# Earlier stores of the prompt keys and values during the projections, and a split clearing of the sample-attention spread buffer

A Trainium2 kernel in raw Bass, reviewed for correctness before it was run.

## The reference

~~~python
import math
import jax, jax.numpy as jnp
from jax import lax
import numpy as np
D_MODEL = 1024
BATCH = 1
SEQ = 512
DEPTH = 1
DEC_BATCH = 8
DEC_SEQ = 8
PAST_LEN = 2048
PAGE_SIZE = 128
M_HEADS = 4
M_HEAD_DIM = 128
M_WIDTH = M_HEADS * M_HEAD_DIM
M_CHUNK = 64
CONV_WIDTH = 4
QK_WIDTH = 2 * M_WIDTH
A_HEADS = 4
A_HEAD_DIM = 128
A_GROUP_WIDTH = A_HEADS * A_HEAD_DIM
WINDOWS = (128, 512, 2048)
DILATIONS = (1, 4, 16)
N_GROUPS = 3
A_OUT_WIDTH = A_GROUP_WIDTH
IN_SPLITS = (QK_WIDTH, M_WIDTH, M_WIDTH, M_HEADS, M_HEADS) + (A_GROUP_WIDTH,) * (3 * N_GROUPS) + (D_MODEL, D_MODEL)
D_IN = sum(IN_SPLITS)
P_HEADS = 8
P_QDIM = 256
P_HALF = P_QDIM // 2
P_NKEYS = 128
P_EXPERTS = P_NKEYS * P_NKEYS
P_TOPK = 16
P_TOKEN_BLOCK = 256
RMS_EPS = 1e-6
kernel_name = 'hybrid_mlstm_dilated_attn_peer_step'
def _rmsnorm(x, g):
    x32 = x.astype(jnp.float32)
    y = x32 * lax.rsqrt(jnp.mean(x32 * x32, axis=-1, keepdims=True) + RMS_EPS)
    return (y * g.astype(jnp.float32)).astype(x.dtype)
def _softmax_lse(s):
    m = jnp.max(s, axis=-1, keepdims=True)
    e = jnp.exp(s - m)
    l = jnp.sum(e, axis=-1, keepdims=True)
    return e / l, (m + jnp.log(l))[..., 0]
def _causal_conv(u, state, w, b):
    L = u.shape[1]
    uu = jnp.concatenate([state.astype(u.dtype), u], axis=1)
    out = b + w[0] * uu[:, 0:L]
    for j in range(1, CONV_WIDTH):
        out = out + w[j] * uu[:, j:j + L]
    return out, uu[:, L:]
def _mlstm_chunkwise(q, k, v, ipre, logf, C0, n0, m0):
    B, H, L, _ = q.shape
    lc = math.gcd(L, M_CHUNK)
    nc = L // lc
    def chunks(t):
        return jnp.moveaxis(t.reshape(t.shape[:2] + (nc, lc) + t.shape[3:]), 2, 0)
    causal = jnp.tril(jnp.ones((lc, lc), dtype=bool))
    def step(carry, inp):
        C, n, m = carry
        qc, kc, vc, ic, fc = inp
        b = jnp.cumsum(fc, axis=-1)
        dmat = b[..., :, None] - b[..., None, :] + ic[..., None, :]
        dmat = jnp.where(causal, dmat, -jnp.inf)
        inter = b + m[..., None]
        mt = jnp.maximum(inter, jnp.max(dmat, axis=-1))
        w_in = jnp.exp(dmat - mt[..., None])
        w_prev = jnp.exp(inter - mt)
        s = jnp.einsum('bhtd,bhsd->bhts', qc, kc) * w_in
        num = jnp.einsum('bhts,bhsv->bhtv', s, vc) + w_prev[..., None] * jnp.einsum('bhtk,bhkv->bhtv', qc, C)
        den = jnp.sum(s, axis=-1) + w_prev * jnp.einsum('bhtk,bhk->bht', qc, n)
        h = num / jnp.maximum(jnp.abs(den), jnp.exp(-mt))[..., None]
        m_new = mt[..., -1]
        w_end = jnp.exp(b[..., -1:] - b + ic - m_new[..., None])
        decay = jnp.exp(b[..., -1] + m - m_new)
        C_new = decay[..., None, None] * C + jnp.einsum('bhs,bhsk,bhsv->bhkv', w_end, kc, vc)
        n_new = decay[..., None] * n + jnp.einsum('bhs,bhsk->bhk', w_end, kc)
        return (C_new, n_new, m_new), h
    (C, n, m), hs = lax.scan(step, (C0, n0, m0),
                             (chunks(q), chunks(k), chunks(v), chunks(ipre), chunks(logf)))
    h = jnp.moveaxis(hs, 0, 2).reshape(B, H, L, v.shape[-1])
    return h, C, n, m
def _band_dilated_attn(q, k, v, window, dil):
    B, S, H, hd = q.shape
    nw = window // dil
    ls = S // dil
    blk = min(nw, ls)
    nb = -(-ls // blk)
    lp = nb * blk
    def sub(t, front):
        t = t.astype(jnp.float32).reshape(B, ls, dil, H, hd)
        return jnp.pad(t, ((0, 0), (front, lp - ls), (0, 0), (0, 0), (0, 0)))
    qs = sub(q, 0).reshape(B, nb, blk, dil, H, hd)
    ks = sub(k, blk).reshape(B, nb + 1, blk, dil, H, hd)
    vs = sub(v, blk).reshape(B, nb + 1, blk, dil, H, hd)
    kb = jnp.concatenate([ks[:, :-1], ks[:, 1:]], axis=2)
    vb = jnp.concatenate([vs[:, :-1], vs[:, 1:]], axis=2)
    s = jnp.einsum('bnqrhd,bnkrhd->bnrhqk', qs, kb) * (hd ** -0.5)
    qi = jnp.arange(blk)[:, None] + blk
    ki = jnp.arange(2 * blk)[None, :]
    dist = qi - ki
    kpos = jnp.arange(nb)[:, None, None] * blk + ki[None] - blk
    mask = (dist >= 0) & (dist <= nw) & (kpos >= 0)
    s = jnp.where(mask[None, :, None, None], s, -jnp.inf)
    p, lse = _softmax_lse(s)
    o = jnp.einsum('bnrhqk,bnkrhd->bnqrhd', p, vb)
    o = o.reshape(B, lp, dil, H, hd)[:, :ls].reshape(B, S, H, hd)
    lse = lse.transpose(0, 1, 4, 2, 3).reshape(B, lp, dil, H)[:, :ls].reshape(B, S, H)
    return o, lse
def _gathered_dilated_attn(q, k, v, buf, window, dil):
    T = q.shape[1]
    Wb = buf.shape[1]
    nw = window // dil
    ek = jnp.concatenate([buf[:, :, 0].astype(k.dtype), k], axis=1)
    ev = jnp.concatenate([buf[:, :, 1].astype(v.dtype), v], axis=1)
    idx = Wb + jnp.arange(T)[:, None] - dil * jnp.arange(nw + 1)[None, :]
    valid = idx >= 0
    idx = jnp.maximum(idx, 0)
    kg = ek[:, idx].astype(jnp.float32)
    vg = ev[:, idx].astype(jnp.float32)
    s = jnp.einsum('bthd,btjhd->bthj', q.astype(jnp.float32), kg) * (q.shape[-1] ** -0.5)
    s = jnp.where(valid[None, :, None, :], s, -jnp.inf)
    p, lse = _softmax_lse(s)
    o = jnp.einsum('bthj,btjhd->bthd', p, vg)
    new_buf = jnp.stack([ek[:, -Wb:], ev[:, -Wb:]], axis=2)
    return o, lse, new_buf
def _peer(h, wq, k1, k2, u, v):
    T = h.shape[0]
    blk = math.gcd(T, P_TOKEN_BLOCK)
    def one_block(hb):
        q = (hb @ wq).reshape(blk, P_HEADS, P_QDIM).astype(jnp.float32)
        s1 = jnp.einsum('thd,nd->thn', q[..., :P_HALF], k1.astype(jnp.float32))
        s2 = jnp.einsum('thd,nd->thn', q[..., P_HALF:], k2.astype(jnp.float32))
        v1, i1 = lax.top_k(s1, P_TOPK)
        v2, i2 = lax.top_k(s2, P_TOPK)
        cand = (v1[..., :, None] + v2[..., None, :]).reshape(blk, P_HEADS, P_TOPK * P_TOPK)
        cidx = (i1[..., :, None] * P_NKEYS + i2[..., None, :]).reshape(blk, P_HEADS, P_TOPK * P_TOPK)
        sc, pos = lax.top_k(cand, P_TOPK)
        eidx = jnp.take_along_axis(cidx, pos, axis=-1)
        g = jax.nn.softmax(sc, axis=-1)
        act = jax.nn.gelu(jnp.einsum('td,thkd->thk', hb, u[eidx]).astype(jnp.float32), approximate=False)
        return jnp.einsum('thk,thkd->td', (g * act).astype(hb.dtype), v[eidx])
    out = lax.map(one_block, h.reshape(T // blk, blk, h.shape[-1]))
    return out.reshape(T, h.shape[-1])
def _layer(x, c, state, prm):
    B, L, _ = x.shape
    dt = x.dtype
    f32 = jnp.float32
    prompt = state is None
    if prompt:
        bufs = (None,) * N_GROUPS
        C0 = jnp.zeros((B, M_HEADS, M_HEAD_DIM, M_HEAD_DIM), f32)
        n0 = jnp.zeros((B, M_HEADS, M_HEAD_DIM), f32)
        m0 = jnp.zeros((B, M_HEADS), f32)
        conv_s = jnp.zeros((B, CONV_WIDTH - 1, QK_WIDTH), dt)
    else:
        bufs = state[:N_GROUPS]
        C0 = state[3].astype(f32)
        n0 = state[4].astype(f32)
        m0 = state[5].astype(f32)
        conv_s = state[6]
    mod = (jax.nn.silu(c) @ prm['w_ada'] + prm['b_ada'])[:, None, :]
    sh1, sc1, ga1, sh2, sc2, ga2 = jnp.split(mod, 6, axis=-1)
    h = _rmsnorm(x, prm['g_pre1']) * (1 + sc1) + sh1
    split_points = np.cumsum(IN_SPLITS)[:-1].tolist()
    parts = jnp.split(h @ prm['w_in'], split_points, axis=-1)
    qk, conv_new = _causal_conv(parts[0], conv_s, prm['conv_w'], prm['conv_b'])
    qk = jax.nn.silu(qk)
    def heads(t):
        return t.reshape(B, L, M_HEADS, M_HEAD_DIM).transpose(0, 2, 1, 3).astype(f32)
    qm = heads(qk[..., :M_WIDTH])
    km = heads(qk[..., M_WIDTH:]) * (M_HEAD_DIM ** -0.5)
    vm = heads(parts[1])
    ipre = (parts[3] + prm['b_igate']).astype(f32).transpose(0, 2, 1)
    logf = jax.nn.log_sigmoid((parts[4] + prm['b_fgate']).astype(f32)).transpose(0, 2, 1)
    hm, C1, n1, m1 = _mlstm_chunkwise(qm, km, vm, ipre, logf, C0, n0, m0)
    hm = hm.transpose(0, 2, 1, 3) * jax.nn.sigmoid(parts[2].astype(f32)).reshape(B, L, M_HEADS, M_HEAD_DIM)
    hm = hm * lax.rsqrt(jnp.mean(hm * hm, axis=-1, keepdims=True) + RMS_EPS)
    hm = (hm.reshape(B, L, M_WIDTH) * prm['mh_norm_g'].astype(f32)).astype(dt)
    branch_a = hm @ prm['w_a']
    outs, lses, new_bufs = [], [], []
    for g in range(N_GROUPS):
        qa, ka, va = (t.reshape(B, L, A_HEADS, A_HEAD_DIM) for t in parts[5 + 3 * g:8 + 3 * g])
        if prompt:
            o, lse = _band_dilated_attn(qa, ka, va, WINDOWS[g], DILATIONS[g])
            keep = min(WINDOWS[g], L)
            nbuf = jnp.stack([ka[:, L - keep:], va[:, L - keep:]], axis=2)
        else:
            o, lse, nbuf = _gathered_dilated_attn(qa, ka, va, bufs[g], WINDOWS[g], DILATIONS[g])
        outs.append(o)
        lses.append(lse)
        new_bufs.append(nbuf)
    wgt = jax.nn.softmax(jnp.stack(lses), axis=0)
    oa = jnp.einsum('gblh,gblhd->blhd', wgt, jnp.stack(outs)).reshape(B, L, A_OUT_WIDTH).astype(dt)
    branch_b = oa @ prm['w_b']
    merged = jax.nn.sigmoid(parts[14]) * branch_a + jax.nn.sigmoid(parts[15]) * branch_b
    x = x + ga1 * _rmsnorm(merged @ prm['w_out'], prm['g_post1'])
    h2 = _rmsnorm(x, prm['g_pre2']) * (1 + sc2) + sh2
    f = _peer(h2.reshape(B * L, D_MODEL), prm['peer_wq'], prm['peer_k1'], prm['peer_k2'],
              prm['peer_u'], prm['peer_v']).reshape(B, L, D_MODEL)
    x = x + ga2 * _rmsnorm(f, prm['g_post2'])
    return x, (new_bufs[0], new_bufs[1], new_bufs[2], C1, n1, m1, conv_new)
def setup_inputs(seed: int = 0) -> dict:
    key = jax.random.key(seed)
    ks = jax.random.split(key, 40)
    f32 = jnp.float32
    def nrm(k, shape, scale):
        return jax.random.normal(k, shape, f32) * scale
    def gain(k, shape):
        return 1.0 + 0.02 * jax.random.normal(k, shape, f32)
    D = D_MODEL
    inp = {}
    inp['x_prompt'] = nrm(ks[0], (BATCH, SEQ, D), 1.0)
    inp['x_sample'] = nrm(ks[1], (DEC_BATCH, DEC_SEQ, D), 1.0)
    for g in range(N_GROUPS):
        inp['cache_win%d_kv' % g] = nrm(ks[2 + g], (DEPTH, DEC_BATCH, min(WINDOWS[g], PAST_LEN), 2, A_HEADS, A_HEAD_DIM), 1.0)
    inp['state_mlstm_C'] = nrm(ks[5], (DEPTH, DEC_BATCH, M_HEADS, M_HEAD_DIM, M_HEAD_DIM), 0.1)
    inp['state_mlstm_n'] = nrm(ks[6], (DEPTH, DEC_BATCH, M_HEADS, M_HEAD_DIM), 0.5)
    inp['state_mlstm_m'] = jax.random.uniform(ks[7], (DEPTH, DEC_BATCH, M_HEADS), f32, 0.0, 2.0)
    inp['state_conv'] = nrm(ks[8], (DEPTH, DEC_BATCH, CONV_WIDTH - 1, QK_WIDTH), 1.0)
    inp['c_prompt'] = nrm(ks[9], (BATCH, D), 1.0)
    inp['c_sample'] = nrm(ks[10], (DEC_BATCH, D), 1.0)
    inp['w_ada'] = nrm(ks[11], (DEPTH, D, 6 * D), 0.5 * D ** -0.5)
    inp['b_ada'] = nrm(ks[12], (DEPTH, 6 * D), 0.02)
    inp['g_pre1'] = gain(ks[13], (DEPTH, D))
    inp['g_post1'] = gain(ks[14], (DEPTH, D))
    inp['g_pre2'] = gain(ks[15], (DEPTH, D))
    inp['g_post2'] = gain(ks[16], (DEPTH, D))
    inp['w_in'] = nrm(ks[17], (DEPTH, D, D_IN), D ** -0.5)
    inp['conv_w'] = nrm(ks[18], (DEPTH, CONV_WIDTH, QK_WIDTH), CONV_WIDTH ** -0.5)
    inp['conv_b'] = nrm(ks[19], (DEPTH, QK_WIDTH), 0.02)
    inp['b_igate'] = nrm(ks[20], (DEPTH, M_HEADS), 0.1)
    inp['b_fgate'] = jnp.linspace(3.0, 6.0, M_HEADS, dtype=f32)[None] + nrm(ks[21], (DEPTH, M_HEADS), 0.1)
    inp['mh_norm_g'] = gain(ks[22], (DEPTH, M_WIDTH))
    inp['w_a'] = nrm(ks[23], (DEPTH, M_WIDTH, D), M_WIDTH ** -0.5)
    inp['w_b'] = nrm(ks[24], (DEPTH, A_OUT_WIDTH, D), A_OUT_WIDTH ** -0.5)
    inp['w_out'] = nrm(ks[25], (DEPTH, D, D), D ** -0.5)
    inp['peer_wq'] = nrm(ks[26], (DEPTH, D, P_HEADS * P_QDIM), D ** -0.5)
    inp['peer_k1'] = nrm(ks[27], (DEPTH, P_NKEYS, P_HALF), P_HALF ** -0.5)
    inp['peer_k2'] = nrm(ks[28], (DEPTH, P_NKEYS, P_HALF), P_HALF ** -0.5)
    inp['peer_u'] = nrm(ks[29], (DEPTH, P_EXPERTS, D), D ** -0.5)
    inp['peer_v'] = nrm(ks[30], (DEPTH, P_EXPERTS, D), (P_HEADS * P_TOPK) ** -0.5)
    return inp
def reference(x_prompt, x_sample, cache_win0_kv, cache_win1_kv, cache_win2_kv,
              state_mlstm_C, state_mlstm_n, state_mlstm_m, state_conv,
              c_prompt, c_sample, w_ada, b_ada, g_pre1, g_post1, g_pre2, g_post2,
              w_in, conv_w, conv_b, b_igate, b_fgate, mh_norm_g, w_a, w_b, w_out,
              peer_wq, peer_k1, peer_k2, peer_u, peer_v):
    yp, ys = x_prompt, x_sample
    new_p, new_s = [], []
    for layer in range(DEPTH):
        prm = {
            'w_ada': w_ada[layer], 'b_ada': b_ada[layer],
            'g_pre1': g_pre1[layer], 'g_post1': g_post1[layer],
            'g_pre2': g_pre2[layer], 'g_post2': g_post2[layer],
            'w_in': w_in[layer], 'conv_w': conv_w[layer], 'conv_b': conv_b[layer],
            'b_igate': b_igate[layer], 'b_fgate': b_fgate[layer], 'mh_norm_g': mh_norm_g[layer],
            'w_a': w_a[layer], 'w_b': w_b[layer], 'w_out': w_out[layer],
            'peer_wq': peer_wq[layer], 'peer_k1': peer_k1[layer], 'peer_k2': peer_k2[layer],
            'peer_u': peer_u[layer], 'peer_v': peer_v[layer],
        }
        yp, sp = _layer(yp, c_prompt, None, prm)
        ys, ss = _layer(ys, c_sample, (cache_win0_kv[layer], cache_win1_kv[layer], cache_win2_kv[layer],
                                       state_mlstm_C[layer], state_mlstm_n[layer], state_mlstm_m[layer],
                                       state_conv[layer]), prm)
        new_p.append(sp)
        new_s.append(ss)
    win0_p, win1_p, win2_p, C_p, n_p, m_p, conv_p = (jnp.stack(z) for z in zip(*new_p))
    win0_s, win1_s, win2_s, C_s, n_s, m_s, conv_s = (jnp.stack(z) for z in zip(*new_s))
    return (yp, ys, win0_p, win1_p, win2_p, C_p, n_p, m_p, conv_p,
            win0_s, win1_s, win2_s, C_s, n_s, m_s, conv_s)
_drawn_inputs = setup_inputs
def setup_inputs(seed=0):
    import zlib
    import numpy as np
    out = dict(_drawn_inputs(seed))
    spreads = {}
    factors = {}
    for name, (base, spread) in spreads.items():
        noise = np.random.default_rng([zlib.crc32(name.encode()), seed]).standard_normal(out[name].shape)
        drawn = base * np.exp(spread * noise) if base else spread * noise
        out[name] = __import__('jax').numpy.asarray(drawn.astype(out[name].dtype))
    for name, factor in factors.items():
        out[name] = (out[name] * factor).astype(out[name].dtype)
    return out
~~~

## The kernel before

This version passed the check below.

Parts that the change does not touch are left out, as marked.

~~~python
from contextlib import ExitStack
import numpy as np
import concourse.bass as bass
from concourse import mybir
F32 = mybir.dt.float32
U32 = mybir.dt.uint32
ALU = mybir.AluOpType
ACT = mybir.ActivationFunctionType
AX = mybir.AxisListType.X
P = 128
D = 1024
KD = D // P
SEQ = 512
PT = SEQ // P
NS, LS = 8, 8
TS = NS * LS
T = SEQ + TS
TH = T // 2
H = 4
G = 3
WINDOWS = (128, 512, 2048)
DILATIONS = (1, 4, 16)
RES = (1, 4, 8)
CW = 4
PH = 8
TOPK = 16
NKEYS = 128
SLOTS = PH * TOPK
EPS = 1e-6
SCALE = float(P) ** -0.5
NEG = -1e30
NC = NS + 1
CHUNK = 512
WITH = P + 1
STEP = P + 2
NR = 3
NCH = PT + 1
# ... lines 38 to 43 left out
HALF = SEQ // 2
NATIVE = HALF + P
# ... lines 46 to 56 left out
NKMAX = max(sum(n for _, _, n, _ in key_cols(i)) for i in range(PT))
def constants():
# ... lines 59 to 88 left out
    return {
        "c_ident": f(np.eye(P)), "c_masks": f(masks), "c_smask": f(smask.reshape(P, -1)),
        "c_tri": f(tri), "c_stri": f(stri), "c_carry": f(np.tile(carry, (H, 1))),
        "c_restart": f(np.tile(restart, (H, 1))), "c_sel": f(sel.reshape(H, H * P)),
        "c_block": f((seq[:, None] == np.arange(NS)[None, :])),
        "c_fold": f(np.tile(np.eye(TS), (P // TS, 1))),
        "c_fold9": f(np.tile(np.eye(32)[:, :NC], (4, 1))),
        "c_iota": f(np.tile(np.arange(TOPK), (P, 1))),
# ... lines 97 to 124 left out
class FirstInput:
    FIRST = 3
    STAT, ROOT, PIECE, FOLD = 0, 2, 6, 7
    QUARTER = T // 4
    PAIRS = KD // 2
    def __init__(self, nc, k, d, ctx, at_pieces, at_small):
        self.k, self.d = k, d
        sb = lambda n, s: ctx.enter_context(nc.sbuf_tensor(n, s, F32))
# ... lines 133 to 147 left out
        (self.s_c, self.s_const, self.s_cs, self.s_silu, self.s_ones, self.s_eps, self.s_sqa, self.s_sqd, self.s_stat, self.s_rt,
         self.s_rs, self.s_bc, self.s_mean_a, self.s_mean_d, self.s_mm, self.s_part, self.s_fold, self.s_scale, self.s_scaled,
         self.s_prompt, self.s_sample, self.s_chain) = (
            k.sem("ada_" + n) for n in ("c", "const", "cs", "silu", "ones", "eps", "square_act", "square_dve", "sums", "root",
                                        "inverse", "spread", "mean_act", "mean_dve", "mm", "part", "fold", "scale", "scaled",
                                        "prompt", "sample", "chain"))
    def load(self, sp, w):
        d, half = self.d, KD // 2
        sp.dma_start(self.cT[:], d["cT"]).then_inc(self.s_c, 16)
# ... lines 157 to 177 left out
    def sums(self, pe):
        Q = self.QUARTER
        pe.wait_ge(self.s_ones, 2)
        for at, (c, done) in enumerate(((0, self.s_sqa), (2, self.s_sqd), (4, self.s_sqa), (6, self.s_sqd))):
            pe.wait_ge(done, at // 2 + 1)
            for cc in (c, c + 1):
                for j in range(4):
# ... lines 185 to 187 left out
    def spread(self, pe):
        Q = self.QUARTER
# ... lines 190 to 248 left out
class LateModulation:
    CHUNKS = 4 * D // CHUNK
    SLOTS = 1
    BANK = 7
    def __init__(self, nc, k, d, ctx):
        sb = lambda n, s: ctx.enter_context(nc.sbuf_tensor(n, s, F32, side="right"))
# ... lines 255 to 259 left out
        self.s_mm, self.s_in, self.s_taken, self.s_rows, self.s_out = (
            k.sem("late_" + n) for n in ("mm", "in", "taken", "rows", "out"))
    def load(self, sp, chunks):
        for w in chunks:
            if w >= self.SLOTS:
                sp.wait_ge(self.s_mm, w - self.SLOTS + 1)
            sp.dma_start(self.ring[:, w % self.SLOTS], self.d["w_ada"][w]).then_inc(
                self.ready[w % self.SLOTS], 16)
    def load_rows(self, sp):
        sp.dma_start(self.bias[:], self.d["b_late"]).then_inc(self.s_in, 16)
        sp.dma_start(self.gain[:], self.d["g_late"]).then_inc(self.s_in, 16)
    def product(self, pe, w):
        pe.wait_ge(self.ready[w % self.SLOTS], 16 * (w // self.SLOTS + 1))
        if w >= 4:
            pe.wait_ge(self.s_taken, w // 4)
# ... lines 275 to 299 left out
def weight_ring(nc, k, name, ctx, slots, side=None):
    ring = Shared()
    ring.w = ctx.enter_context(nc.sbuf_tensor(name + "_ring", [P, slots, KD, CHUNK], F32, side=side))
    ring.ready = [k.sem(f"{name}_w_ready{r}") for r in range(slots)]
    ring.slots, ring.loaded = slots, 0
    return ring
def attention_projections(nc, k, d, a, held, late, first):
    jobs = []
    for n in range(2 * G):
        def take(act, j, halves, n=n):
            row = a.qk[:, H * n + j, :]
            if n == 1:
                act.activation(row[:, 0:TH], halves[0], ACT.Copy)
# ... lines 313 to 324 left out
    for n, (kind, _, _) in enumerate(jobs):
        units += [(n, j) for j in range(CHUNK // P if kind == "feature" else NCH)]
    last_unit = {}
    for u, (n, _) in enumerate(units):
        last_unit[n] = u
    folded = [u for u, (n, j) in enumerate(units) if jobs[n][0] == "token" and j == PT]
    ps, hT = k.ps, k.hT
    def banks(u):
        return (4, 5) if u == 2 else (u % 2, 2 + u % 2)
    wring, ready, slots = held.w, held.ready, held.slots
    s_mm, s_ev, s_half, s_whole = (k.sem(f"ap_{n}") for n in ("mm", "taken", "half", "whole"))
    with nc.Block() as block:
        @block.gpsimd
        def _(pool):
            first.fill(pool)
            for u in range(len(units) - 3):
                pool.wait_ge(s_mm, u + 1)
                for _ in range(1 + u % 2):
                    dst, src = k.rolls.pop()
                    pool.dma_start(dst, src).then_inc(k.s_roll, 16)
        @block.sync
        def _(sp):
            first.load(sp, wring[:, 0])
            for n in range(1, slots):
                sp.dma_start(wring[:, n], jobs[n][1]).then_inc(ready[n], 16)
            a.masks.load(sp)
            late.load(sp, range(1))
            late.load_rows(sp)
            for n in range(slots, len(jobs)):
                sp.wait_ge(s_mm, last_unit[n - slots] + 1)
                late.load(sp, range(n - slots + 1, n - slots + 2))
                sp.dma_start(wring[:, n % slots], jobs[n][1]).then_inc(ready[n % slots], 16)
            late.load(sp, range(len(jobs) - slots + 1, late.CHUNKS))
            late.store(sp)
        @block.tensor
        def _(pe):
            def feature(u, j, w, c):
                on = dict(start=c == 0, stop=c == KD - 1)
                left, right = banks(u)
                pe.matmul(ps[:, left, 0:TH], w[:, c, j * P:(j + 1) * P], hT[:, c, 0:TH], **on)
                return pe.matmul(ps[:, right, 0:TH], w[:, c, j * P:(j + 1) * P], hT[:, c, TH:T], **on)
            first.sums(pe)
            pe.wait_ge(first.s_cs, 1)
            pe.wait_ge(first.s_silu, 1)
            first.piece(pe, 0)
            first.spread(pe)
            pe.wait_ge(first.s_const, 48)
            first.folded(pe, 0)
            for c in range(KD):
                if c + 1 < KD:
                    first.piece(pe, c + 1)
                pe.wait_ge(first.qk_ready[c // 2], 16)
                pe.wait_ge(first.s_prompt, c + 1)
                pe.wait_ge(first.s_sample, c + 1)
                for u in range(first.FIRST):
                    mm = feature(u, u, wring[:, 0], c)
# ... lines 381 to 384 left out
            for u in range(first.FIRST, len(units)):
                n, j = units[u]
                if j == 0:
                    pe.wait_ge(ready[n % slots], 16 * (n // slots + (n % slots > 0)))
                pe.wait_ge(s_ev, u - 1)
                w = wring[:, n % slots]
                if u in folded:
                    for c in range(KD // 2):
# ... lines 393 to 410 left out
        def _(dve):
            chain = Chain(dve, first.s_chain)
            dve.memset(k.cs[:], 0.0).then_inc(first.s_cs, 1)
            first.squares_dve(dve, 0)
# ... lines 415 to 443 left out
        def _(act):
# ... lines 445 to 462 left out
            for u, (n, j) in enumerate(units):
                if u in folded:
                    act.wait_ge(s_whole, folded.index(u) + 1)
                    act.wait_ge(s_ev, u)
                    act.sem_inc(s_ev, 1)
                    continue
# ... lines 469 to 472 left out
                else:
                    r = tile_rows(j)
                    ins = jobs[n][2](act, j, r, ps[0:r, u % 2, :])
                ins.then_inc(s_ev, 1)
class Masks:
    def __init__(self, nc, k, d, ctx):
        self.d = d
        self.tile = ctx.enter_context(nc.sbuf_tensor("pa_masks", [P, 2 * NATIVE + 2 * HALF], F32))
        self.loaded = k.sem("pa_masks")
    def load(self, sp):
        sp.dma_start(self.tile[:], self.d["c_masks"]).then_inc(self.loaded, 16)
    def of(self, i, g, n):
        end = (1 + parity_of(i)[0]) * NATIVE if g == 0 else 2 * NATIVE + g * HALF
        return self.tile[:, end - n:end]
class MlstmProjections:
    SLOTS = 2
    BANK = 6
    WIDE = CHUNK // 2
    def __init__(self, nc, k, d, m, ctx):
        self.k, self.m = k, m
        self.ring = ctx.enter_context(nc.sbuf_tensor("mp_ring", [P, self.SLOTS, KD, self.WIDE], F32))
# ... lines 494 to 498 left out
        for load in range(self.loads):
            self.pieces += [(load, j) for j in range(4 if load < 4 else NCH)]
            self.last.append(len(self.pieces))
        self.done_pe = self.done_act = 0
    def load(self, sp, loads):
        for n in loads:
            if n >= self.SLOTS:
                sp.wait_ge(self.s_mm, self.last[n - self.SLOTS])
            sp.dma_start(self.ring[:, n % self.SLOTS], self.weights[n]).then_inc(self.ready[n % self.SLOTS], 16)
    def product(self, pe, count):
        for u in range(self.done_pe, self.done_pe + count):
            n, j = self.pieces[u]
            if j == 0:
                pe.wait_ge(self.ready[n % self.SLOTS], 16 * (n // self.SLOTS + 1))
            if u >= 2:
                pe.wait_ge(self.s_taken, u - 1)
            w, hT, bank = self.ring[:, n % self.SLOTS], self.k.hT, self.BANK + u % 2
            for c in range(KD):
                on = dict(start=c == 0, stop=c == KD - 1)
# ... lines 518 to 534 left out
                else:
                    act.activation(m.raw[:, b, CW - 1 + TH:CW - 1 + SEQ], res[:, 0:SEQ - TH], ACT.Copy)
                    out = m.rawS[:, b].rearrange("p (s l) -> p s l", s=NS)[:, :, CW - 1:CW - 1 + LS]
                    ins = act.activation(out, res[:, SEQ - TH:TH].rearrange("p (s l) -> p s l", s=NS), ACT.Copy)
            else:
                r, first = tile_rows(j), n % 2 * H // 2
                ins = act.activation(m.v[0:r, j, first:first + H // 2, 0:P],
                                     res[0:r, 0:self.WIDE].rearrange("p (h n) -> p h n", n=P), ACT.Copy)
            ins.then_inc(self.s_taken, 1)
        self.done_act += count
def prompt_attention(nc, k, d, a, m):
    steps = [(i, h) for i in range(PT) for h in range(H)]
    N = len(steps)
    with ExitStack() as ctx:
        sb = lambda n, s, dt=F32: ctx.enter_context(nc.sbuf_tensor(n, s, dt))
        prob = placed(nc, "pa_prob", [P, 2, NKMAX], k.keep)
        probT = placed(nc, "pa_probT", [P, 2, NKMAX], k.keep + 8 * NKMAX)
        mx = sb("pa_mx", [P, N, 4])
        nb = sb("pa_nb", [P, N])
        den = sb("pa_den", [P, N])
        rden = sb("pa_rden", [P, N])
        s_s, s_max, s_exp, s_norm, s_t, s_te, s_pv, s_o, s_chain, s_kv = (
            k.sem("pa_" + n) for n in ("scores", "max", "exp", "norm", "turned", "turned_taken", "pv",
                                       "out", "chain", "kv"))
        ps = k.ps
        flat = ps[:, 3:6, :].rearrange("p b n -> p (b n)")
        pv = ps[:, 5, CHUNK - P:]
        mp = MlstmProjections(nc, k, d, m, ctx)
        first_pieces = [1] * 10 + [0] * 6
        with nc.Block() as block:
            @block.sync
            def _(sp):
                mp.load(sp, range(mp.SLOTS))
                for g in range(G):
                    mp.load(sp, range(mp.SLOTS + g, mp.SLOTS + g + 1))
                    sp.dma_start(d["kT_p"][g], a.qk[:, (2 * g + 1) * H:(2 * g + 2) * H, :]).then_inc(s_kv, 16)
                    sp.dma_start(d["v_p"][g], a.v[:, :, g, :]).then_inc(s_kv, 16)
                mp.load(sp, range(mp.SLOTS + G, mp.loads))
                sp.dma_start(m.keys, d["kcacheA"][0]).then_inc(k.s_ahead, 16)
                sp.wait_ge(s_kv, 16 * 2 * G)
            @block.gpsimd
            def _(pool):
                for s in range(N):
                    pool.wait_ge(s_t, s + 1)
                    for _ in range(min(3 if s % 2 else 2, len(k.rolls))):
                        dst, src = k.rolls.pop()
                        pool.dma_start(dst, src).then_inc(k.s_roll, 16)
            @block.tensor
            def _(pe):
                def scores(s):
                    i, h = steps[s]
                    if s >= 1:
                        pe.wait_ge(s_max, s)
                    for g, first, n, _ in key_cols(i):
                        own = parity_tile(i) * P
                        mm = pe.matmul(ps[:, g, 0:n], a.qk[:, 2 * g * H + h, own:own + P],
                                       a.qk[:, (2 * g + 1) * H + h, first:first + n], start=True, stop=True)
                    mm.then_inc(s_s, 1)
                scores(0)
                for s, (i, h) in enumerate(steps):
                    if s + 1 < N:
                        scores(s + 1)
                    mp.product(pe, first_pieces[s])
                    pe.wait_ge(s_norm, s + 1)
                    if s >= 1:
                        pe.wait_ge(s_o, s)
                    nk = sum(n for _, _, n, _ in key_cols(i)) // P
                    for b in range(nk):
                        mm = pe.transpose(flat[:, b * P:(b + 1) * P], prob[:, s % 2, b * P:(b + 1) * P], k.ident[:])
                    mm.then_inc(s_t, 1)
                    mp.product(pe, 1)
                    pe.wait_ge(s_te, s + 1)
                    b = 0
                    for g, first, n, _ in key_cols(i):
                        for t in range(first // P, (first + n) // P):
                            mm = pe.matmul(pv, a.v[:, t, g, h * P:(h + 1) * P],
                                           probT[:, s % 2, b * P:(b + 1) * P], start=b == 0, stop=b == nk - 1)
                            b += 1
                    mm.then_inc(s_pv, 1)
            @block.vector
            def _(dve):
                chain = Chain(dve, s_chain)
                dve.wait_ge(a.masks.loaded, 16)
                for s, (i, h) in enumerate(steps):
                    dve.wait_ge(s_s, s + 1)
                    if s >= 2:
                        dve.wait_ge(s_t, s - 1)
                    for g, first, n, at in key_cols(i):
                        ins = dve.tensor_tensor_reduce(prob[:, s % 2, at:at + n], ps[:, g, 0:n],
# ... lines 624 to 626 left out
                    chain.step(dve.tensor_reduce(mx[:, s, 3:4], mx[:, s, 0:G], AX, ALU.max))
                    dve.tensor_scalar(nb[:, s:s + 1], mx[:, s, 3:4], -SCALE, None, ALU.mult).then_inc(s_max, 1)
                    dve.wait_ge(s_exp, s + 1)
                    chain.step(dve.reciprocal(rden[:, s:s + 1], den[:, s:s + 1]))
                    nk = sum(n for _, _, n, _ in key_cols(i))
                    dve.tensor_scalar(prob[:, s % 2, 0:nk], prob[:, s % 2, 0:nk], rden[:, s:s + 1], None,
                                      ALU.mult).then_inc(s_norm, 1)
            @block.scalar
            def _(act):
                def turned(s):
                    i, h = steps[s]
                    nk = sum(n for _, _, n, _ in key_cols(i))
                    mp.take(act, first_pieces[s])
                    act.wait_ge(s_t, s + 1)
                    if s >= 2:
                        act.wait_ge(s_pv, s - 1)
                    for b in range(0, nk, 512):
                        m = min(512, nk - b)
                        ins = act.activation(probT[:, s % 2, b:b + m], flat[:, b:b + m], ACT.Copy)
                    ins.then_inc(s_te, 1)
                    mp.take(act, 1)
                    act.wait_ge(s_pv, s + 1)
                    parity, half = parity_of(i)
                    out = by_parity(k.oaT[:, h, half * HALF:(half + 1) * HALF])[:, parity, :]
                    act.activation(out, pv, ACT.Copy).then_inc(s_o, 1)
                for s, (i, h) in enumerate(steps):
                    nk = sum(n for _, _, n, _ in key_cols(i))
                    act.wait_ge(s_max, s + 1)
                    act.activation(prob[:, s % 2, 0:nk], prob[:, s % 2, 0:nk], ACT.Exp, bias=nb[:, s:s + 1],
                                   scale=SCALE, accum_out=den[:, s:s + 1]).then_inc(s_exp, 1)
                    if s >= 1:
                        turned(s - 1)
                turned(N - 1)
class SampleAttention:
    UNITS = ([(0, 0)] + [(1, r) for r in range(RES[1])], [(2, r) for r in range(4)], [(2, r) for r in range(4, RES[2])])
    PARTS = len(UNITS)
    ALL = sum(UNITS, [])
    NW = len(ALL) * H
    NZ = 2
    SR = 3
    QUADS = 2
    AQ = NS // QUADS
    QT = AQ * LS
    OLD, NEW = G * P, G * TS
    SCORES, NEWS = 5, 7
    TURNED, OUT, SUMS = 5, 7, 3
    def __init__(self, nc, k, d, ctx, ahead):
        self.k, self.d, self.ahead = k, d, ahead
        sb = lambda n, s: ctx.enter_context(nc.sbuf_tensor(n, s, F32))
        self.ring = sb("sa_ring", [P, self.SR, len(self.UNITS[0]) * H * P])
        self.spread = sb("sa_spread", [P, self.NZ, (self.NW + 1) * self.QT])
        self.sc = sb("sa_sc", [P, self.QUADS, self.OLD + self.NEW])
        at_mask = aligned(nc.sbuf_base)
# ... lines 680 to 685 left out
        self.arrived = [0] * self.SR
        (self.s_zero, self.s_mask, self.s_used, self.s_spread, self.s_news, self.s_nb, self.s_exp, self.s_norm, self.s_turned,
         self.s_taken, self.s_chain, self.s_out) = (
            k.sem("sa_" + n) for n in ("zero", "mask", "used", "spread", "news", "max", "exp", "norm", "turned", "taken",
                                       "chain", "out"))
        self.jobs = [(v, s, part) for v in range(2) for s in range(NS) for part in range(self.PARTS)]
    def load(self, sp, jobs):
        d, ring = self.d, self.ring
        for n in jobs:
            v, s, part = self.jobs[n]
            slot = self.slot(n)
            if n > self.SR:
                sp.wait_ge(self.s_used, n - self.SR + 1)
            units = self.UNITS[part]
            if v == 0:
                src = d["kcacheA"][s] if part == 0 else d["kcacheB"][s][:, (part - 1) * 4 * H * P:part * 4 * H * P]
                sp.dma_start(ring[:, slot, 0:len(units) * H * P], src).then_inc(self.ready[slot], 16)
            else:
                for g in sorted({g for g, _ in units}):
                    mine = [(u, r) for u, (g_, r) in enumerate(units) if g_ == g]
                    at, first, many = mine[0][0], mine[0][1], len(mine)
                    dst = ring[:, slot, at * H * P:(at + many) * H * P].rearrange("p (r n) -> p r n", r=many)
                    src = d[f"cache{g}"][s].rearrange("(j r two n) -> j r two n", r=DILATIONS[g], two=2,
                                                      n=H * P)[:, first:first + many, 1, :]
                    sp.dma_start(dst, src).then_inc(self.ready[slot], 16)
    def slot(self, n):
        return (n - 1) % self.SR
    def zero(self, pool):
        pool.memset(self.spread[:], 0.0).then_inc(self.s_zero, 1)
    def places(self, n, g):
        QT = self.QT
        o = [u[0] for u in self.ALL].index(g) * H * QT + QT - LS
        step = H * QT + 1
        v = self.spread[:, n % self.NZ, o:o + RES[g] * step].rearrange("p (r x) -> p r x", x=step)[:, :, 0:H * QT]
        return v.rearrange("p r (h y) -> p r h y", y=QT)[:, :, :, 0:LS - RES[g] + 1:RES[g]]
    def turned(self, q, g):
        n = q * G + g
        return self.k.ps[:, self.TURNED + n // 4, (n % 4) * P:(n % 4 + 1) * P]
    def turned_new(self, q, g):
        n = q * G + g + 2
        return self.k.ps[0:TS, self.TURNED + 1 + n // 4, (n % 4) * P:(n % 4 + 1) * P]
    def lay(self, dve, n):
        s, a = n % NS, n % self.AQ
        if n == 0:
            dve.wait_ge(self.s_zero, 1)
        if n >= self.NZ:
            dve.wait_ge(self.s_used, self.PARTS * (n - self.NZ + 1))
        if n == NS:
            dve.wait_ge(self.s_taken, 1)
        for g in range(G):
            if n < NS:
                src = self.k.qkS[:, 2 * g * H:(2 * g + 1) * H, s * LS:(s + 1) * LS]
            else:
                src = self.pT[:, s // self.AQ * G + g, :].rearrange("p (h n) -> p h n", h=H)[:, :, a * LS:(a + 1) * LS]
            ins = dve.tensor_copy(self.places(n, g), src.rearrange("p h (j r) -> p r h j", r=RES[g]))
        ins.then_inc(self.s_spread, 1)
    def zeros(self, pe, bank, first, n):
        for h in range(H):
            pe.matmul(self.k.ps[h * self.QT:(h + 1) * self.QT, bank, first:first + n], self.spread[:, 0, self.NW * self.QT:],
                      self.k.hT[:, 0, 0:n], start=True, stop=False, skip_group_check=True)
    def begin(self, pe):
        k, QT = self.k, self.QT
        for q in range(self.QUADS):
            for g in range(G):
                for h in range(H):
                    o = (q * G + g) * TS
                    mm = pe.matmul(k.ps[h * QT:(h + 1) * QT, self.NEWS, o:o + TS],
                                   k.qkS[:, 2 * g * H + h, q * QT:(q + 1) * QT], k.qkS[:, (2 * g + 1) * H + h, :],
                                   start=True, stop=True)
        mm.then_inc(self.s_news, 1)
        pe.wait_ge(self.s_zero, 1)
        for q in range(self.QUADS):
            self.zeros(pe, self.SCORES + q, 0, self.OLD)
# ... lines 759 to 761 left out
    def product_part(self, pe, n, part):
        ps, QT = self.k.ps, self.QT
        v, s = divmod(n, NS)
        q = s // self.AQ
# ... lines 766 to 777 left out
        for u, (g, r) in enumerate(units):
            last = s % self.AQ == self.AQ - 1 and r == RES[g] - 1 and (v == 0 or g == G - 1)
            for h in range(H):
                rows = slice(h * QT, (h + 1) * QT)
                o = ps[rows, self.OUT, q * P:(q + 1) * P] if v else ps[rows, self.SCORES + q, g * P:(g + 1) * P]
                at = (w + 1) * QT - (s % self.AQ + 1) * LS
                mm = pe.matmul(o, self.spread[:, n % self.NZ, at:at + QT], keys[:, (u * H + h) * P:(u * H + h + 1) * P],
                               start=False, stop=last, skip_group_check=True)
                w += 1
# ... lines 787 to 798 left out
    def exponentials(self, act):
        act.wait_ge(self.s_nb, 1)
        for q in range(self.QUADS):
            ins = act.activation(self.sc[:, q], self.sc[:, q], ACT.Exp, bias=self.nb[:, q:q + 1], scale=SCALE,
                                 accum_out=self.den[:, q:q + 1])
        ins.then_inc(self.s_exp, 1)
    def normalised(self, dve, chain):
        dve.wait_ge(self.s_exp, 1)
        chain.step(dve.reciprocal(self.rden[:], self.den[:]))
        dve.tensor_tensor(self.sc[:], self.sc[:], broadcast_mid(self.rden[:], self.OLD + self.NEW, 2),
                          ALU.mult).then_inc(self.s_norm, 1)
    def turn(self, pe):
        OLD, sc, ident = self.OLD, self.sc, self.k.ident
        pe.wait_ge(self.s_norm, 1)
        for q in range(self.QUADS):
            for g in range(G):
# ... lines 815 to 859 left out
A_, W_, E_, X_ = range(4)
GATES = ((1, 0), (1, 1), (0, 0), (0, 1))
CG_LOADS = NS * SampleAttention.PARTS
def conv_and_gates(nc, k, d, m, sa):
    RAWS = NS * (CW - 1 + LS)
    with ExitStack() as ctx:
        sb = lambda n, s, dt=F32: ctx.enter_context(nc.sbuf_tensor(n, s, dt))
# ... lines 867 to 878 left out
        WIDE = CHUNK // 2
# ... lines 880 to 888 left out
        FIRST_HALVES = (2, 2, 1, 1, 1, 1, 1, 1)
        SECOND = len(FIRST_HALVES)
        HEADS_ORDER = tuple(range(H, 2 * H)) + tuple(range(H))
# ... lines 892 to 895 left out
        with nc.Block() as block:
# ... lines 897 to 920 left out
            def _(pool):
                sa.zero(pool)
                pool.memset(m.rows, 0.0).then_inc(s_zero, 1)
                pool.memset(m.v[:, :, :, P:WITH], 1.0)
                for at, b in enumerate(HEADS_ORDER[0:H]):
                    pool.wait_ge(s_silu, at + 1)
                    pool.tensor_scalar(m.qk[:, b, :], m.qk[:, b, :], SCALE, None, ALU.mult).then_inc(s_sc, 1)
                pool.wait_ge(s_sc, H)
            @block.tensor
            def _(pe):
# ... lines 931 to 944 left out
                def gate_columns():
                    pe.wait_ge(s_exp, 1)
                    kinds = k.ident[:].rearrange("p (a x) -> p a x", x=32)[:, :, 0:H]
                    for c in range(NCH):
# ... lines 949 to 971 left out
            def _(act):
# ... lines 973 to 992 left out
                def silu(at):
                    b = HEADS_ORDER[at]
                    act.wait_ge(s_cv, at + 1)
                    act.activation(m.qk[:, b, :], m.qk[:, b, :], ACT.Silu).then_inc(s_silu, 1)
                act.wait_ge(sa.s_used, 1)
                output_gates(range(0, 3))
                act.wait_ge(s_rows, 1)
                for kind in (W_, E_, X_):
                    act.activation(row_of(kind), row_of(kind), ACT.Exp)
                act.activation(m.decay[:], m.decay[:], ACT.Exp).then_inc(s_exp, 1)
                output_gates(range(3, 5))
                silu(0)
# ... lines 1005 to 1017 left out
            def _(dve):
# ... lines 1019 to 1047 left out
                def gate_rows():
# ... lines 1049 to 1068 left out
                    dve.tensor_copy(mlast[:, PT:], Ms[:, :, LS - 1])
                    dve.wait_ge(s_zero, 1)
                    chain.step(dve.tensor_tensor(row_of(A_), ig[:], bb[:], ALU.subtract))
                    chain.step(dve.tensor_scalar(row_of(E_), mt[:], -1.0, None, ALU.mult))
# ... lines 1073 to 1103 left out
class Merge:
    COLS = slice(0, 2 * P)
    UNITS = 2 * KD
    ORDER = tuple(range(1, 2 * KD, 2)) + tuple(range(0, 2 * KD, 2))
    GATE, BRANCH = 5, 6
    def __init__(self, nc, k, d, o, ctx):
        self.k, self.d, self.o = k, d, o
        self.sig = ctx.enter_context(nc.sbuf_tensor("mg_sig", [P, 2, GROUPED], F32))
        self.s_gate, self.s_branch, self.s_sig, self.s_taken, self.s_add = (
            k.sem("mg_" + n) for n in ("gate", "branch", "sigmoid", "taken", "add"))
    def load(self, sp, t):
        if t >= 2:
            sp.wait_ge(self.s_branch, t - 1)
# ... lines 1117 to 1150 left out
def mlstm_and_merge(nc, k, d, m, sa, o):
    LAST = NCH - 1
    before_sums = lambda c: 2 * c - 1
    after_sums = lambda c: 2 * c
    TAIL = 2 * LAST + 1
    with ExitStack() as ctx:
        sb = lambda n, s, dt=F32: ctx.enter_context(nc.sbuf_tensor(n, s, dt))
        C = sb("ml_C", [P, H, STEP])
# ... lines 1159 to 1178 left out
        UPDATE = ((1, 2), (3, 7), (1, 2), (3, 7))
        by_head = lambda bank, r: ps[0:r, bank, :].rearrange("p (h t) -> p h t", h=H)
        INTRA, INTER, NEXT = 1, 2, 3
        LAST_HEAD = {INTRA: (0, 0), INTER: (4, 0), NEXT: (0, STEP)}
# ... lines 1183 to 1187 left out
        with nc.Block() as block:
# ... lines 1189 to 1250 left out
            def _(pe):
# ... lines 1252 to 1264 left out
                def sums(c):
                    r, cols = tile_rows(c), tile_cols(c)
                    pe.wait_ge(s_s, c + 1)
                    if c == 0:
                        pe.wait_ge(s_z, 2)
# ... lines 1270 to 1339 left out
            def _(act):
                act.activation(m.o[:, 0:PT, :], m.o[:, 0:PT, :], ACT.Sigmoid)
                act.activation(m.o[0:TS, PT, :], m.o[0:TS, PT, :], ACT.Sigmoid).then_inc(m.s_o, 1)
                sa.exponentials(act)
                for c in range(NCH):
# ... lines 1345 to 1375 left out
            def _(dve):
# ... lines 1377 to 1380 left out
                for c in range(NCH):
# ... lines 1382 to 1390 left out
                    dve.tensor_tensor(sT[0:r, :, 0:r], w[0:r, :, 0:r], by_head(2, r)[:, :, 0:r],
                                      ALU.mult).then_inc(s_s, 1)
                    if c == 0:
                        sa.lay(dve, NS)
# ... lines 1395 to 1417 left out
                    if c == 0:
                        dve.wait_ge(m.s_o, 1)
                    for h in range(H):
                        ins = dve.scalar_tensor_tensor(hn[0:r, h, 0:P], hn[0:r, h, 0:P], rd[0:r, h:h + 1],
# ... lines 1422 to 1452 left out
GROUP = 2
GROUPED = GROUP * P
REST = T - GROUPED
BLOCKS = ([(i, h) for h in range(PH) for i in range(GROUP)] + [(i, h) for h in range(PH) for i in range(GROUP, PT)]
          + [(PT, h) for h in range(heads_of(PT))])
FINAL = {i: b for b, (i, _) in enumerate(BLOCKS)}
ROUNDS = 2 * PH
QUERY_BANK, SCORE_BANK, SUM_BANK, SIDE_BANK = 0, 1, 2, 6
# ... lines 1461 to 1486 left out
RING = 10
BATCH = 2
PER = TOPK // BATCH
SIDE_FIRST, SIDE_EARLY = 2, 2
FIRST_ROUTE, ROUTE, SCORE, SCORED = 3, 6, 2, 4
SQUARE, MEAN, ROOT, FINISH = 2, 3, 4, 5
WIDE = RING + 2
GROWN = 46 * RING
# ... lines 1495 to 1502 left out
def output_and_experts(nc, k, d, e, front):
    with ExitStack() as ctx:
        sb = lambda n, s, dt=F32: ctx.enter_context(nc.sbuf_tensor(n, s, dt))
# ... lines 1506 to 1531 left out
        HALF_BANKS = (SCORE_BANK, 4)
# ... lines 1533 to 2061 left out
def build(nc, d):
    with ExitStack() as ctx:
        sb = lambda n, s, dt=F32, c=ctx: c.enter_context(nc.sbuf_tensor(n, s, dt))
        k = Shared()
        k.early = []
        def early_sem(n):
            k.early.append(nc.alloc_semaphore(n))
            return k.early[-1]
        k.s_roll = ctx.enter_context(nc.semaphore("rolled"))
        k.sem = early_sem
        k.ps = ctx.enter_context(nc.psum_tensor("ps", [P, 8, 512], F32))
# ... lines 2073 to 2077 left out
        k.shift1 = sb("shift1", [P, KD, NC])
        k.scale1 = sb("scale1", [P, KD, NC])
        k.rolls = roll_pieces(d)
        k.n_rolls = len(k.rolls)
        trunk = sb("trunk", [P, 2 * KD, T])
        k.hT, k.oaT, k.hmT = trunk[:, 0:KD, :], trunk[:, KD:KD + H, :], trunk[:, KD + H:, :]
        ml, raws = ExitStack(), ExitStack()
        with ExitStack() as att, ExitStack() as beside:
            k.cs = sb("silu_c", [P, KD, 32], F32, att)
            held = weight_ring(nc, k, "ap", beside, NR, "right")
            k.s_const = k.sem("constants")
            k.square = trunk[:, KD:, :]
            k.qkS = sb("qkS", [P, 2 * G * H, TS], F32, att)
            k.vS = sb("vS", [TS, G, H * P], F32, att)
            with ExitStack() as pa:
                a = Shared()
                at_qk = aligned(nc.sbuf_base)
                a.qk = sb("a_qk", [P, 2 * G * H, SEQ], F32, pa)
                at_v = aligned(nc.sbuf_base)
                a.v = sb("a_v", [P, PT, G, H * P], F32, pa)
                a.masks = Masks(nc, k, d, pa)
                late = LateModulation(nc, k, d, beside)
                with ExitStack() as start:
                    first = FirstInput(nc, k, d, start, at_qk, at_qk + 4 * KD * KD * 2 * P)
                    attention_projections(nc, k, d, a, held, late, first)
                beside.close()
                o = Shared()
                o.unit = ctx.enter_context(nc.sbuf_tensor("side_unit", [P, 2, KD + H, P], F32, side="right"))
                o.merged = ctx.enter_context(nc.sbuf_tensor("merged", [P, KD, GROUPED], F32, side="right"))
                k.keep = nc.sbuf_top
                ms = lambda n, s: ml.enter_context(nc.sbuf_tensor(n, s, F32, side="right"))
                m = Shared()
                m.v, m.o = ms("m_v", [P, NCH, H, STEP]), ms("m_o", [P, NCH, H * P])
                rs = lambda n, s: raws.enter_context(nc.sbuf_tensor(n, s, F32, side="right"))
                m.raw, m.rawS = rs("m_raw", [P, 2 * H, CW - 1 + SEQ]), rs("m_rawS", [P, 2 * H, NS * (CW - 1 + LS)])
                m.keys = m.o[:].rearrange("p t n -> p (t n)")
                k.s_ahead = ctx.enter_context(nc.semaphore("sa_ahead"))
                prompt_attention(nc, k, d, a, m)
            nc.clear_and_free_semaphores(k.early)
            nc.all_engine_barrier()
            k.sem = lambda n: ctx.enter_context(nc.semaphore(n))
            at_ring = aligned(nc.sbuf_base)
            sa = SampleAttention(nc, k, d, att, m.keys)
# ... lines 2121 to 2123 left out
            ls = lambda n, s: att.enter_context(nc.sbuf_tensor(n, s, F32))
            m.at_qk = aligned(nc.sbuf_base)
            m.qk = ls("m_qk", [P, 2 * H, T])
            m.at_rows = aligned(nc.sbuf_base)
            m.rows = ls("m_rows", [P, 4, T])[:, 0, :]
# ... lines 2129 to 2131 left out
            m.new = ls("m_new", [H, 1 + NS])
            m.s_const, m.s_new, m.s_o = k.sem("m_const"), k.sem("m_new_out"), k.sem("m_output_gate")
            conv_and_gates(nc, k, d, m, sa)
            raws.close()
# ... lines 2136 to 2154 left out
def kernel(**inputs):
# ... lines 2156 to 2158 left out
    W = H * P
# ... lines 2160 to 2170 left out
    ins = {
# ... lines 2172 to 2183 left out
        "b_gates": np.tile(np.concatenate([np.stack([a["b_igate"][0], a["b_fgate"][0]], 1),
# ... lines 2185 to 2217 left out
    d = {n: nc.dram_tensor("in_" + n, x.shape, mybir.dt.from_np(x.dtype), kind="ExternalInput").ap()
         for n, x in ins.items()}
    d.update({n: nc.dram_tensor("out_" + n, s, F32, kind="ExternalOutput").ap() for n, s in outs.items()})
    d["rows"] = nc.dram_tensor("rows", (NC, 4, D), F32, kind="Internal").ap()
# ... lines 2222 to 2244 left out
~~~

## The change

The prompt key and value stores move out of the prompt-attention block, where they competed with the mLSTM weight loads, into the projection block. Each key group is stored once its four rows have been evacuated, and the first two value groups follow the late modulation store. Only the last value group remains for the attention block, and one shared semaphore counts all six stores. Separately, the clearing of the sample-attention spread buffer is split so that the zero columns come first, and the tensor engine can begin its zeroing products without waiting for the whole buffer.

~~~diff
--- before.py
+++ after.py
@@ -353,10 +353,17 @@
             for n in range(slots, len(jobs)):
                 sp.wait_ge(s_mm, last_unit[n - slots] + 1)
                 late.load(sp, range(n - slots + 1, n - slots + 2))
                 sp.dma_start(wring[:, n % slots], jobs[n][1]).then_inc(ready[n % slots], 16)
+                done = n - slots
+                if done < 2 * G and done % 2:
+                    sp.wait_ge(s_ev, last_unit[done] + 1)
+                    sp.dma_start(d["kT_p"][done // 2], a.qk[:, done * H:(done + 1) * H, :]).then_inc(a.s_kv, 16)
             late.load(sp, range(len(jobs) - slots + 1, late.CHUNKS))
             late.store(sp)
+            for g in range(G - 1):
+                sp.wait_ge(s_ev, last_unit[2 * G + g] + 1)
+                sp.dma_start(d["v_p"][g], a.v[:, :, g, :]).then_inc(a.s_kv, 16)
         @block.tensor
         def _(pe):
             def feature(u, j, w, c):
                 on = dict(start=c == 0, stop=c == KD - 1)
@@ -552,11 +559,11 @@
         mx = sb("pa_mx", [P, N, 4])
         nb = sb("pa_nb", [P, N])
         den = sb("pa_den", [P, N])
         rden = sb("pa_rden", [P, N])
-        s_s, s_max, s_exp, s_norm, s_t, s_te, s_pv, s_o, s_chain, s_kv = (
+        s_s, s_max, s_exp, s_norm, s_t, s_te, s_pv, s_o, s_chain = (
             k.sem("pa_" + n) for n in ("scores", "max", "exp", "norm", "turned", "turned_taken", "pv",
-                                       "out", "chain", "kv"))
+                                       "out", "chain"))
         ps = k.ps
         flat = ps[:, 3:6, :].rearrange("p b n -> p (b n)")
         pv = ps[:, 5, CHUNK - P:]
         mp = MlstmProjections(nc, k, d, m, ctx)
@@ -564,15 +571,12 @@
         with nc.Block() as block:
             @block.sync
             def _(sp):
                 mp.load(sp, range(mp.SLOTS))
-                for g in range(G):
-                    mp.load(sp, range(mp.SLOTS + g, mp.SLOTS + g + 1))
-                    sp.dma_start(d["kT_p"][g], a.qk[:, (2 * g + 1) * H:(2 * g + 2) * H, :]).then_inc(s_kv, 16)
-                    sp.dma_start(d["v_p"][g], a.v[:, :, g, :]).then_inc(s_kv, 16)
-                mp.load(sp, range(mp.SLOTS + G, mp.loads))
+                sp.dma_start(d["v_p"][G - 1], a.v[:, :, G - 1, :]).then_inc(a.s_kv, 16)
+                mp.load(sp, range(mp.SLOTS, mp.loads))
                 sp.dma_start(m.keys, d["kcacheA"][0]).then_inc(k.s_ahead, 16)
-                sp.wait_ge(s_kv, 16 * 2 * G)
+                sp.wait_ge(a.s_kv, 16 * 2 * G)
             @block.gpsimd
             def _(pool):
                 for s in range(N):
                     pool.wait_ge(s_t, s + 1)
@@ -710,9 +714,12 @@
                     sp.dma_start(dst, src).then_inc(self.ready[slot], 16)
     def slot(self, n):
         return (n - 1) % self.SR
     def zero(self, pool):
-        pool.memset(self.spread[:], 0.0).then_inc(self.s_zero, 1)
+        end = self.NW * self.QT
+        pool.memset(self.spread[:, 0, end:], 0.0).then_inc(self.s_zero, 1)
+        pool.memset(self.spread[:, 0, 0:end], 0.0)
+        pool.memset(self.spread[:, 1:], 0.0).then_inc(self.s_zero, 1)
     def places(self, n, g):
         QT = self.QT
         o = [u[0] for u in self.ALL].index(g) * H * QT + QT - LS
         step = H * QT + 1
@@ -726,9 +733,9 @@
         return self.k.ps[0:TS, self.TURNED + 1 + n // 4, (n % 4) * P:(n % 4 + 1) * P]
     def lay(self, dve, n):
         s, a = n % NS, n % self.AQ
         if n == 0:
-            dve.wait_ge(self.s_zero, 1)
+            dve.wait_ge(self.s_zero, 2)
         if n >= self.NZ:
             dve.wait_ge(self.s_used, self.PARTS * (n - self.NZ + 1))
         if n == NS:
             dve.wait_ge(self.s_taken, 1)
@@ -2095,8 +2102,9 @@
                 a.qk = sb("a_qk", [P, 2 * G * H, SEQ], F32, pa)
                 at_v = aligned(nc.sbuf_base)
                 a.v = sb("a_v", [P, PT, G, H * P], F32, pa)
                 a.masks = Masks(nc, k, d, pa)
+                a.s_kv = k.sem("pa_kv")
                 late = LateModulation(nc, k, d, beside)
                 with ExitStack() as start:
                     first = FirstInput(nc, k, d, start, at_qk, at_qk + 4 * KD * KD * 2 * P)
                     attention_projections(nc, k, d, a, held, late, first)
~~~

## The check

The check is the build for the chip, then a run in the instruction-level simulator with its race detector on. The run must end, and the outputs must be finite and agree with the reference within bounds. The ways it can end:

A. it passes
B. a data race: two accesses to the same memory (SBUF, PSUM or DRAM) that nothing orders, a PSUM bank conflict among them
C. a semaphore race: a wait that different increments can meet, or an increment or clear that is not ordered with a wait and can change what the wait sees
D. deadlock or hang: instructions wait on each other for ever, whether the build finds the cycle, the simulator stops, or the run times out
E. NaN or inf turns up in an output or on the way
F. wrong values: finite, but they differ from the reference by more than the check allows
G. a read of memory that was never written or still holds another tile's data, or an access out of bounds
H. the build refuses the kernel: no space, an operand or instruction that the hardware rules do not allow, or a check of the builder such as low-precision accumulation
I. the chip stops the program with an error

## The review, before the run

**Store count.** `attention_projections` has 6 feature jobs of 4 units and, from the indexing, 3 token jobs of 5 units. That makes `last_unit` 3, 7, 11, 15, 19, 23, 28, 33, 38.
- With `slots` = 3, n runs 3..8 and `done` runs 0..5. The odd values 1, 3, 5 store `kT_p[0..2]` from rows `done * H:(done + 1) * H`, the same rows as the old `(2 * g + 1) * H` slice.
- `range(G - 1)` stores `v_p[0]` and `v_p[1]`; the attention block stores `v_p[2]`.
- Six increments of 16 meet `sp.wait_ge(a.s_kv, 16 * 2 * G)` = 96. No partial count is waited on, so stores sharing the semaphore cannot satisfy it early.

**Writes before the early reads.** ACT evacuates the units in order and ends each with an increment of `s_ev`.
- The key stores wait for 8, 16 and 24, which are the last units of jobs 1, 3 and 5. The last ACT copy of a unit carries the increment and covers the earlier copies on that engine, as the probT copies with `s_te` already assume.
- The value stores wait for 29 and 34, where the last unit is folded. There ACT executes `act.wait_ge(s_ev, u)` before `act.sem_inc(s_ev, 1)`, so the increment cannot overtake the previous token copy. The increments of `s_ev` are totally ordered.

**Writes during the reads.** Later ACT units write other `a.qk` rows.
- While `v_p[0]` or `v_p[1]` is in flight, ACT may write `a.v[:, j, 2, :]`. Those bytes interleave with the ones being read but do not overlap them.
- FirstInput scratch shares this space, but its products precede the first evacuations. Its use is unchanged.

**Lifetime across blocks.** Prompt attention only reads `a.qk` and `a.v`. The 96 wait precedes `clear_and_free_semaphores` and the barrier, and only afterwards does SampleAttention reuse the space. `a.s_kv` comes from `k.sem` while that is still `early_sem`, and it replaces the old semaphore of the same name.

**Deadlock.** At n = 4, SP has already passed `s_mm` >= 8 when it waits for `s_ev` >= 8. ACT then needs nothing more from SP to finish unit 7. The same holds at 16 and 24. The wring load is issued before each new wait. The value waits follow every load that this block needs, and the mLSTM loads start in the next block.

**Split clearing.** NW = 13 * 4 = 52 and QT = 32, so `end` = 1664 of 1696 columns.
- `zeros` reads `self.spread[:, 0, self.NW * self.QT:]`, exactly the first memset's bytes, after PE's wait for 1.
- `lay` now waits for 2 before DVE touches either slot. The middle memset has no increment, but the third follows it on Pool. The GPSIMD reference page of the Trainium skill has each core finish its share of one instruction before starting the next, and completion needs all cores. The third completion therefore covers the second, and the two increments stay ordered.
- The last position `lay` writes is 664 + 7*129 + 96 = 1663, so it never enters the zero columns.
- Product windows end at most at 1664 - 8 + 32 = 1688. They include cleared bytes from several memsets, ordered through DVE's wait for 2 and then `s_spread`.
- The three memsets cover both slots without overlap, so nothing is left unwritten.

**Shapes and numerics.** DMA shapes, layouts and arithmetic are unchanged. SBUF use and semaphore count are also unchanged.

**Least trusted place.** It is the unsignalled middle memset on Pool, together with the interleaved `a.v` stores beside ACT's writes. Either would fail only if the race detector ignored completion order on Pool or compared bounding ranges instead of bytes.

Chances: A 0.89, B 0.04, C 0.02, D 0.02, E 0.00, F 0.01, G 0.01, H 0.01, I 0.00.

Forecast: A

## The result

The version passed the check. It also gave the right result on a Trainium2 chip.

## Which parts matter

Each of these was run through the same check:

- the change without its part at lines 357 to 359 (from `late.load(sp, range(len(jobs) - slots + 1, late.CHUNKS))`) of the kernel before: deadlocked ("DeadlockException: Deadlock detected! / simulate(): machine quiescent with 5 timeline(s) still parked — deadlock: /   core 0 I-2519: parked on SemWait { wait: SyncWait { sync_type: semaphore, id: 106, ant_name: Some("pa_kv"), wait_mode: sem_ge_imm, wait_value: Some(96), wait_reg: None }, receive_overhead_ns: 0 }")
- the change without its part at lines 714 to 714 (from `pool.memset(self.spread[:], 0.0).then_inc(self.s_zero, 1)`) of the kernel before: deadlocked ("DeadlockException: Deadlock detected! / simulate(): machine quiescent with 15 timeline(s) still parked — deadlock: /   core 0 I-2583: parked on SemWait { wait: SyncWait { sync_type: semaphore, id: 106, ant_name: Some("sa_used"), wait_mode: sem_ge_imm, wait_value: Some(2), wait_reg: None }, receive_overhead_ns: 0 }")

## Why

The change moves five of six stores forward and splits one clearing. It holds because every count still closes and each early access has its own wait. The two runs with a part left out show how exact those counts are.

**Six stores, one total.** In the projection block, `done` takes 0..5 and its odd values 1, 3 and 5 store three key groups. `range(G - 1)` then stores two value groups, and the attention block stores the last. That makes 6 × 16 = 96, which `sp.wait_ge(a.s_kv, 16 * 2 * G)` needs. The DMA page of the Trainium skill warns that a partial value of a shared DMA semaphore does not say which transfer has landed. Here only the full total is awaited.

The run without the part from `late.load(sp, range(len(jobs) - slots + 1, late.CHUNKS))` confirms it. The missing increments stand earlier in code, in the projection block. The waiter stands later, at the end of SP's list in prompt attention. It parked on `pa_kv` at 96. The count stays at 64 if only the two value stores were removed, or 16 if the key stores went too; the line range does not fully separate the two. Nothing after that can raise it.

**Data written before it is read.** Key jobs 1, 3 and 5 end at units 7, 15 and 23. `sp.wait_ge(s_ev, last_unit[done] + 1)` waits for 8, 16 and 24, and ACT raises `s_ev` in unit order. For values, the last units 28 and 33 are folded. ACT runs `act.wait_ge(s_ev, u)` before `act.sem_inc(s_ev, 1)`, so counts 29 and 34 imply that the preceding token copies finished. Waiting only on `s_mm` would have ordered the store after the product but not after ACT's copy, a race between ACT and the DMA (not run).

**Space not reused too early.** The 96 wait precedes `nc.clear_and_free_semaphores(k.early)` and the barrier. SampleAttention is allocated only after them. Prompt attention shows only reads of `a.qk` and `a.v`.

**Split clearing.** `end` is 52 × 32 = 1664 of 1696 columns. The first memset covers exactly what `zeros` reads through `self.spread[:, 0, self.NW * self.QT:]`, so the tensor engine's wait for 1 is enough. `lay` waits for 2, which comes from the last memset. The middle memset has no increment but precedes the last on the same engine. The last position `lay` writes is 664 + 7·129 + 96 = 1663, so columns from 1664 stay zero. Leaving `lay` at 1 would have let DVE write while Pool was still clearing (not run).

The run with the old single memset shows that the counts are paired. Pool raises `s_zero` once at the start of `conv_and_gates`, and DVE waits for 2 in `lay` for n = 0. By the names, the tensor engine then lacks its `s_spread` data and cannot raise `s_used`. The printed waiter sits on `sa_used` at 2, which fits `n - self.SR + 1` for job 4 in `load`. The lines that raise `s_used` are left out, so the middle of this chain is inferred.

**Not settled.** No run tested a weaker wait, a different memset order or a missing `s_ev` wait. No timing is shown, so whether the earlier stores save time is open. FirstInput's scratch use of this space lies partly in lines left out; the pass and the chip run vouch for it.

## On a chip

The version also gave the right result on a Trainium2 chip, so that question is answered for the runs made. What a simulator pass alone leaves open is whether the unsignalled middle memset is covered by the last one's completion on eight separate cores. The GPSIMD page of the Trainium skill supports this, since each core finishes its share before starting the next instruction and completion needs all eight.

## The review in hindsight

The forecast was right. The deciding step was counting the increments: "Six increments of 16 meet `sp.wait_ge(a.s_kv, 16 * 2 * G)` = 96." The first run with a part left out deadlocked at exactly that wait. The second pairing was also found: "`lay` now waits for 2 before DVE touches either slot", set against the two increments in `zero`. The second run, with one increment in place of two, hung the kernel; its printed waiter is `sa_used`, which the code places downstream of this wait.

The two places it trusted least, the unsignalled memset and the interleaved `a.v` stores, were argued in the review and passed the race detector. The deadlock argument for SP's new waits also held. One omission is harmless: group 1 of `a.v` may also be written while `v_p[0]` is in flight, in bytes just as separate as those of group 2. The statement that FirstInput's products precede the first evacuations rests partly on left-out lines and is supported here by the pass rather than by printed code.

## What to carry to other kernels

When stores move between blocks but share one completion semaphore, count every increment over every trip against the final wait: leaving out one part of the moved stores parked the kernel at 96. When one signalled instruction is split into several, check each waiter against the new count: one increment under a wait for 2 hung the kernel. Wait only for the full total on a semaphore shared by several DMAs in flight together, because partial values do not tell which transfer has landed.
